# A change to a kernel

A Trainium2 kernel in raw Bass. Each change is traced through the code before it is run; then its result is given, and at the end why.

## The inputs

From the reference program:

~~~python
D_MODEL = 1024
BATCH = 1
SEQ = 256
DEPTH = 2
CHUNK = 64
EPS = 1e-6
SGU_BLOCK = 128
SGU_GROUPS = 8
SGU_WIDTH = D_MODEL // 2
SGU_GDIM = SGU_WIDTH // SGU_GROUPS
GDN_HEADS = 4
GDN_DK = 128
GDN_DV = 128
GDN_CONV = 4
GDN_QK = GDN_HEADS * GDN_DK
GDN_V = GDN_HEADS * GDN_DV
CONV_CH = 2 * GDN_QK + GDN_V
IN_EVEN = 2 * SGU_WIDTH + CONV_CH + GDN_V + 2 * GDN_HEADS
SPLITS_EVEN = (SGU_WIDTH, 2 * SGU_WIDTH, 2 * SGU_WIDTH + CONV_CH,
               2 * SGU_WIDTH + CONV_CH + GDN_V, 2 * SGU_WIDTH + CONV_CH + GDN_V + GDN_HEADS)
MIX_EVEN = SGU_WIDTH + GDN_V
SB_HEADS = 16
SB_DIM = D_MODEL // SB_HEADS
SB_BLOCK = 128
D_FF = 2816
N_EXPERTS = 8
TOP_K = 2
N_EVEN = (DEPTH + 1) // 2
N_ODD = DEPTH // 2
kernel_name = 'hybrid_sgu_gdn_stickbreak_moe_trunk'
~~~

The reference program's inputs, by name, type and shape:

~~~text
x: float32 [1, 256, 1024]
e_norm1: float32 [1, 1024]
e_w_in: float32 [1, 1024, 3080]
e_sgu_ln_g: float32 [1, 512]
e_sgu_ln_b: float32 [1, 512]
e_sgu_w: float32 [1, 8, 128, 128]
e_sgu_b: float32 [1, 8, 128]
e_conv_w: float32 [1, 4, 1536]
e_a_log: float32 [1, 4]
e_dt_bias: float32 [1, 4]
e_o_norm: float32 [1, 128]
e_w_out: float32 [1, 1024, 1024]
e_norm2: float32 [1, 1024]
e_ffn_w1: float32 [1, 1024, 2816]
e_ffn_w3: float32 [1, 1024, 2816]
e_ffn_w2: float32 [1, 2816, 1024]
o_norm1: float32 [1, 1024]
o_w_qkv: float32 [1, 1024, 3072]
o_w_out: float32 [1, 1024, 1024]
o_norm2: float32 [1, 1024]
o_router: float32 [1, 1024, 8]
o_moe_w1: float32 [1, 8, 1024, 2816]
o_moe_w3: float32 [1, 8, 1024, 2816]
o_moe_w2: float32 [1, 8, 2816, 1024]
final_norm: float32 [1024]
~~~

## The kernel

This version passes the check below. Parts that the changes do not touch are left out, as marked.

~~~python
import math
from collections import namedtuple
from contextlib import ExitStack
import concourse.bass as bass
from concourse import mybir
F32 = mybir.dt.float32
F32R = mybir.dt.float32r
I32 = mybir.dt.int32
ALU = mybir.AluOpType
ACT = mybir.ActivationFunctionType
AX = mybir.AxisListType
P = 128
# ... lines 13 to 16 left out
def trunk(nc, x, e_norm1, e_w_in, e_sgu_ln_g, e_sgu_ln_b, e_sgu_w, e_sgu_b, e_conv_w, e_a_log,
          e_dt_bias, e_o_norm, e_w_out, e_norm2, e_ffn_w1, e_ffn_w3, e_ffn_w2, o_norm1, o_w_qkv,
          o_w_out, o_norm2, o_router, o_moe_w1, o_moe_w3, o_moe_w2, final_norm, out):
    SEQ, D = x.shape[1], x.shape[2]
    TILES, DC = SEQ // P, D // P
    SGU_W = e_sgu_ln_g.shape[1]
    G = e_sgu_w.shape[1]
    GD = SGU_W // G
    H = e_a_log.shape[1]
# ... lines 26 to 31 stand in the diff
    FF = e_ffn_w1.shape[2]
    FC = FF // P
    NE = o_router.shape[2]
    CW = 256
    SLOTS, SMALL = P, 64
# ... lines 37 to 42 left out
    R_EVEN, RING, SPLITS = 5, 11, 3
    N_IN, N_OUT, N_QKV = 12, D // CW, 3 * D // CW
    N_QK = 2 * D // CW
    FG = FF // CW
    PER = 3 * FG
    A_OUT, A_FFN = N_IN, N_IN + N_OUT
    A_QKV = A_FFN + PER
# ... lines 50 to 52 left out
    HC = DC // 2
# ... lines 54 to 63 left out
    Z_BANKS, V_BANKS = 4, (4, 5)
# ... lines 65 to 130 left out
        at = slot_of(A_MOE) * DC * CW
# ... lines 132 to 166 left out
        at, spot, behind = (A_MOE % SPLITS) * DC * CW, {}, {}
# ... lines 168 to 197 left out
    with ExitStack() as ctx:
        def sb(name, shape, dt=F32, stack=ctx):
            return stack.enter_context(nc.sbuf_tensor(name, shape, dt))
        def sem(name):
            return ctx.enter_context(nc.semaphore(name))
# ... lines 203 to 205 left out
        xn = sb("xn", [P, TILES, D])
        x_at = nc.sbuf_base
        x_hi = sb("x_hi", [P, DC, SEQ], F32R)
        x_lo = sb("x_lo", [P, DC, SEQ], F32R)
        gain_at = nc.sbuf_base
        gain = sb("gain", [P, 2, D])
        ident = sb("ident", [P, P])
# ... lines 213 to 217 left out
        before = sb("before", [P, P])
        from_at = nc.sbuf_base
        neg_from = sb("neg_from", [P, P])
# ... lines 221 to 227 stand in the diff
        w_ba = sb("w_ba", [P, DC, 2 * H])
        ba_hi = sb("ba_hi", [P, DC, 2 * H], F32R)
        ba_lo = sb("ba_lo", [P, DC, 2 * H], F32R)
        all_hi = sb("all_hi", [P, SPLITS * PIECE], F32R)
# ... lines 232 to 240 left out
        r_small = sb("r_small", [P, 6, TILES])
# ... lines 242 to 257 left out
        rows_raw = kd[:, 0, :]
# ... lines 259 to 278 left out
        w_router = sb("w_router", [P, DC, NE])
# ... lines 280 to 282 left out
        odd = ExitStack()
# ... lines 284 to 289 stand in the diff
        lg = level[:, 0:6, :].rearrange("p a b -> p (a b)").rearrange("p (a n) -> p a n", a=2)
        att_more = gain[:, 0, 0:2 * NZ].rearrange("p (a n) -> p a n", a=2)
        PAIRS = ((0, 2), (1, 3), (4,), (5,), (6,), (7,))
        GROUP = {pr: k for k, prs in enumerate(PAIRS) for pr in prs}
        def pairs_of(t, k):
            prs = PAIRS[k]
            return t[:, prs[0]:prs[-1] + 1:2, :]
# ... lines 297 to 302 stand in the diff
        silu_s = sb("silu_s", [P, TILES, CW])
        h_act = sb("h_act", [P, 2, TILES, CW])
        hT_hi = sb("hT_hi", [P, 2, 2, SEQ], F32R)
# ... lines 306 to 355 left out
        ps = ctx.enter_context(nc.psum_tensor("ps", [P, 8, 512], F32))
        def two(b):
            return ps[:, b:b + 2, :].rearrange("p b n -> p (b n)")
        ld_ba, ld_small, ld_rows, ld_ws, ld_lng, ld_bias, ld_wr = (
            sem(n) for n in ("ld_ba", "ld_small", "ld_rows", "ld_ws", "ld_lng", "ld_bias", "ld_wr"))
        ld_x = [sem("ld_x0"), sem("ld_x1")]
        ld_gain = [sem("ld_gain0"), sem("ld_gain1")]
        ring_in = [sem(f"ring_in{i}") for i in range(ARRIVE)]
        hi_done, lo_done, piece_used = sem("hi_done"), sem("lo_done"), sem("piece_used")
# ... lines 365 to 375 stand in the diff
        conv_done, silu_even = sem("conv_done"), sem("silu_even")
        gc_done, gc_sb, row_done, exp_row_ready = sem("gc_done"), sem("gc_sb"), sem("row_done"), sem("exp_row_ready")
        gcols_act, kbe_scale = sem("gcols_act"), sem("kbe_scale")
        sq_ready, l2_done, rn_ready, qk_ready = sem("sq_ready"), sem("l2_done"), sem("rn_ready"), sem("qk_ready")
        kb_ready, gam_arg, gam_exp, kk_done, attn_ready, lt_ready = (
            sem(n) for n in ("kb_ready", "gam_arg", "gam_exp", "kk_done", "attn_ready", "lt_ready"))
        qd_ready, turn_done, vb_ready, kbe_ready, kd_ready = (
            sem(n) for n in ("qd_ready", "turn_done", "vb_ready", "kbe_ready", "kd_ready"))
        t_done, t_ready, x_done, x_ready, xt_done, xt_ready = (
            sem(n) for n in ("t_done", "t_ready", "x_done", "x_ready", "xt_done", "xt_ready"))
        sol_done, sol_u, sol_w = sem("sol_done"), sem("sol_u"), sem("sol_w")
# ... lines 387 to 391 left out
        gelu_v, ln_var, ln_rstd, v_ready, mix_done, ya_ready = (
            sem(n) for n in ("gelu_v", "ln_var", "ln_rstd", "v_ready", "mix_done", "ya_ready"))
        silu_done, act_ready, hT_done, hTh_ready, hTl_ready = (
            sem(n) for n in ("silu_done", "act_ready", "hT_done", "hTh_ready", "hTl_ready"))
# ... lines 396 to 400 left out
        lgt_done, r_exp, r_d, sel_ready, pos_done, table_ready, items_ready = (
            sem(n) for n in ("lgt_done", "r_exp", "r_d", "sel_ready", "pos_done", "table_ready", "items_ready"))
        prep_col, prep_done, gather_done, back_done, xgh_ready, xgl_ready, back_ready = (
            sem(n) for n in ("prep_col", "prep_done", "gather_done", "back_done", "xgh_ready", "xgl_ready", "back_ready"))
        y_act, y_vec, scat_done, scat_added = sem("y_act"), sem("y_vec"), sem("scat_done"), sem("scat_added")
        raw_used, gated_done, order_ready = sem("raw_used"), sem("gated_done"), sem("order_ready")
        out_ready, out_sem = sem("out_ready"), sem("out_sem")
# ... lines 408 to 411 left out
        V_AT = {1: (1, 0), 3: (1, 1), 5: (2, 0), 6: (2, 1), 7: (3, 0), 9: (3, 1)}
# ... lines 413 to 419 stand in the diff
            else:
# ... lines 421 to 445 left out
        def used(eng, i, n=None):
            eng.wait_ge(piece_used, i + 1 if n is None else n * PER + (i + 1))
# ... lines 448 to 454 left out
        def _(sp):
# ... lines 456 to 518 left out
            def load_item(it, e):
                for p in range(PER):
                    sp.wait_ge(lo_done, sp.snap(it * PER + (A_ITEM + p - RING + 1)))
                    for m, w, rows, cs in item_sources(p, o_moe_w1, o_moe_w3, o_moe_w2):
                        src = w[0][bass.ds(e, 1), rows, cs]
                        if ITEM[p][0] == "up":
                            src = src.rearrange("e (c p) n -> p (e c) n", p=P)
                        else:
                            src = src.rearrange("e p d -> p (e d)")
# ... lines 528 to 536 left out
            for t in range(TILES):
                sp.wait_ge(out_ready, t + 1)
                sp.dma_start(out[0, t * P:(t + 1) * P, :], xn[:, t, :]).then_inc(out_sem, 16)
            sp.wait_ge(out_sem, 16 * TILES)
        @block.gpsimd
        def _(pool):
            own = [0]
            def after(ins):
                own[0] += 1
                ins.then_inc(pool_own, 1)
                pool.wait_ge(pool_own, own[0])
            def keep(t, pattern, base, cm, op=ALU.is_ge, fill=0.0):
# ... lines 549 to 558 stand in the diff
            pool.affine_select(out=ident[:, :], in_=ident[:, :], pattern=[[-1, P]], compare_op=ALU.not_equal, fill=1.0,
                               base=0, channel_multiplier=1).then_inc(ident_ready, 1)
# ... lines 561 to 566 stand in the diff
            pool.memset(ones[:, :], 1.0)
# ... lines 568 to 599 left out
            pool.drain().then_inc(masks_ready, 1)
            pool.wait_ge(ln_var, 1)
# ... lines 602 to 609 stand in the diff
            mask2 = before[:, :].unsqueeze(1).to_broadcast([P, 2, P])
            def diag(t):
                return t.rearrange("p (a n) -> p a n", n=P)[:, 0:3:2, :]
            def mask_sp(i):
                pool.wait_ge(sp_ready, i + 1)
                pool.tensor_tensor(diag(sp_m[:, i % 2]), diag(sp_m[:, i % 2]), mask2, ALU.mult).then_inc(spm_ready, 1)
# ... lines 616 to 619 left out
            for i in range(SB_H + 2):
                if i < SB_H:
                    mask_sp(i)
                if i >= 2:
                    mask_att(i - 2)
            pool.wait_ge(oh_done, SB_H)
            gain_load(4, final_norm)
        @block.scalar
        def _(act):
            own = [0]
            def after(ins):
# ... lines 631 to 652 stand in the diff
                    if i >= SPLITS:
                        used(act, i - SPLITS)
                    slot = slots[i]
                else:
                    slot, turn = (i - A_ITEM) % RING, (i - A_ITEM) // RING
                    act.wait_ge(ring_in[slot], n * PER_SLOT + arrive_end(slot) + 32 * (turn + 1))
                    used(act, i - SPLITS, n)
                act.activation(w_hi[i % SPLITS][:, :], ring[slot][:, :], ACT.Copy).then_inc(hi_done, 1)
            def split_step_hi(st):
                (v, off), = st.pieces
                act.wait_ge(ring_in[arrive_sem(v)], arrive_count(v))
                used(act, SPOT[st.at][1])
# ... lines 665 to 671 stand in the diff
            split_hi(2)
            act.wait_ge(ba_sb, 1)
            act.activation(small[:, 1], ba[:, :, 0:H], ACT.Exp, scale=-1.0).then_inc(gb_act, 1)
            act.wait_ge(ld_small, 32)
            act.activation(small[:, 2, 0, :], small[:, 0, 1, :], ACT.Exp).then_inc(gb_act, 1)
# ... lines 677 to 680 left out
            def copy_conv(i):
# ... lines 682 to 687 left out
                for m in range(2):
                    c = (KCONV - 1) * CONV_C + 2 * i + m
                    ins = act.activation(qkvT[:, 2 * i + m, :], ps[:, i % 4, m * SEQ:(m + 1) * SEQ], ACT.Copy,
                                         scale=colt[:, c:c + 1])
# ... lines 692 to 766 left out
            for b in range(2):
# ... lines 768 to 771 left out
                act.activation(rn[:, hs, :], rn[:, hs, :], ACT.Exp, scale=-0.5).then_inc(on_ready, 1)
            for b in range(2):
                act.wait_ge(yb_ready, b + 1)
# ... lines 775 to 781 stand in the diff
                    for t in range(tiles):
# ... lines 783 to 789 stand in the diff
                        used(act, first + at_down(g - 2), n)
                    act.activation(hT_hi[:, g % 2, :, 0:tiles * P], ps[:, 7 if tiles == 2 else 3, 0:2 * tiles * P].rearrange(
                        "p (j n) -> p j n", j=2), ACT.Copy).then_inc(hTh_ready, 1)
                for p in parts:
# ... lines 794 to 802 left out
                    if p + SPLITS < PER + ahead:
                        split_hi(first + p + SPLITS, n)
# ... lines 805 to 819 stand in the diff
                act.wait_ge(z_done, i + 1)
# ... lines 821 to 825 left out
            def att_part(i):
                act.wait_ge(after_done, i + 1)
                if i >= 4:
                    act.wait_ge(oh_done, i - 3)
# ... lines 830 to 837 stand in the diff
                    used(act, A_WO - 1)
                act.activation(pairs_of(x_hi, k), pair_bank(k), ACT.Copy).then_inc(oh_hi, 1)
            for i in range(SB_H + 2):
# ... lines 841 to 844 left out
                if i in EVAC_AT:
                    evac_v(EVAC_AT.index(i))
                for k in PAIRS_AT.get(i, ()):
                    heads_hi(k)
# ... lines 849 to 865 stand in the diff
                    act.wait_ge(gather_done, 2 * q + b + 1)
                    src = ps[:, gather_bank(q, b), :]
                    if big(q):
                        ins = act.activation(xg_hi[:, 4 * b:4 * b + 4, :], src.rearrange("p (c n) -> p c n", c=4), ACT.Copy)
                    else:
                        ins = act.activation(xg_raw[:, 4 * b:4 * b + 4, :], src[:, 0:4 * SMALL].rearrange("p (c n) -> p c n", c=4),
                                             ACT.Copy)
                    ins.then_inc(xgh_ready, 1)
# ... lines 874 to 879 left out
            def turned_hi(n, parts=range(PARTS)):
                for b in parts:
                    act.wait_ge(hT_done, TURN0 + PARTS * n + b + 1)
                    blocks = turn_blocks(b)
                    src = ps[:, turn_bank(n, b), 0:P * len(blocks)].rearrange("p (j n) -> p j n", n=P)
                    m = m_hi if big(PHASE[n][0]) else m_raw
                    act.activation(m[n % 2][:, blocks[0]:blocks[-1] + 1, :], src, ACT.Copy).then_inc(hTh_ready, 1)
            def finished(q):
                stepped(act, last_step("down", LAST[q]))
                if big(q):
                    ins = act.activation(y_exp[:, 512:D], ps[:, 7, :], ACT.Copy)
                else:
                    ins = act.activation(y_small[SMALL:P, :], ps[SMALL:P, 6, :], ACT.Copy)
# ... lines 893 to 918 left out
            def evac_xg(k):
                for b in range(2):
                    act.wait_ge(gather_done, k * 2 + (2 * NE + b + 1))
                    act.activation(x_hi[:, 4 * b:4 * b + 4, 0:SLOTS], ps[:, 6 + b, :].rearrange("p (c n) -> p c n", c=4),
                                   ACT.Copy).then_inc(xgh_ready, 1)
            act.wait_ge(items_ready, 1)
            n_more = act.value_load(item_i[0:1, 0, 0:1], min_val=0, max_val=7)
            with act.If(n_more > 0):
                used(act, A_ITEM - 1)
                with act.Fori(0, n_more) as it:
                    for p in range(SPLITS):
                        split_hi(A_ITEM + p, it)
# ... lines 931 to 937 stand in the diff
            def norm_turn(k):
# ... lines 939 to 954 stand in the diff
            def project_T(i, bank, parts=range(2), fresh=None):
# ... lines 956 to 980 left out
            def narrow_turn(bank, zT):
                n = zT.shape[0]
                for t in range(TILES):
                    last = pe.transpose(ps[:, bank, t * n:(t + 1) * n], zT[:, t * P:(t + 1) * P], ident[0:n, 0:n])
# ... lines 985 to 992 stand in the diff
            def decay_rows():
# ... lines 994 to 998 left out
                mm(ps[:, 6, U:2 * U], ones[:, :], g, start=True, stop=True).then_inc(gc_done, 1)
# ... lines 1000 to 1173 left out
            def ffn(tiles, first, unit0, group0, x, n=None, between=None, parts=ALL_PARTS, fresh=None):
# ... lines 1175 to 1203 left out
                def down(g):
# ... lines 1205 to 1207 left out
                    for t in range(tiles):
                        tok = slice(t * P, (t + 1) * P)
                        for j in range(2):
                            for hf in range(2):
                                cs = slice(j * D + hf * 512, j * D + (hf + 1) * 512)
# ... lines 1213 to 1230 left out
            norm_turn(1)
            ffn(TILES, A_FFN, 0, 0, (x_hi, x_lo), fresh=1)
# ... lines 1233 to 1241 stand in the diff
                for s, c0, n in ((0, 0, 2 * P), (1, 2 * P, P)):
                    for i in (2 * pr, 2 * pr + 1):
                        rows = slice((i % 2) * SB_D, (i % 2 + 1) * SB_D)
# ... lines 1245 to 1248 left out
            def sums(i):
                pe.wait_ge(spm_ready, i + 1)
                o, sp_i = ps[:, i % Z_BANKS], sp_m[:, i % 2]
                mm(o[:, 0:NZ], neg_from[:, :], sp_i[:, 0:NZ], start=False, stop=True, skip_group_check=True)
# ... lines 1253 to 1259 stand in the diff
                    pe.wait_ge(oh_ready, k - 1)
                o = pair_bank(k)[(i % 2) * SB_D:(i % 2 + 1) * SB_D, PAIRS[k].index(pr)]
                a, dims = att_of(i), slice(i * SB_D, (i + 1) * SB_D)
                mm(o[:, 0:2 * P], v_att[:, 0, dims], a[:, 0:2 * P], start=True, stop=False)
                mm(o[:, P:2 * P], v_att[:, 1, dims], a[:, 2 * P:NZ], start=False, stop=True)\
# ... lines 1265 to 1271 stand in the diff
                pe.wait_ge(oh_ready, GROUP[c] + 1)
                pe.wait_ge(lo_done, i + 1)
                for hf in range(2):
                    cs = slice((c % 2) * D + hf * 512, (c % 2) * D + (hf + 1) * 512)
# ... lines 1276 to 1284 left out
            for i in range(SB_H + 2):
# ... lines 1286 to 1295 left out
                if i in V_AT:
# ... lines 1297 to 1303 stand in the diff
            for c in (6, 7):
# ... lines 1305 to 1313 left out
            mm(o[:, 0:NE], before[:, :], r2[:, 3, 0, :], start=True, stop=True)
            mm(o[:, NE:2 * NE], before[:, :], r2[:, 3, 1, :], start=True, stop=False)
            mm(o[:, NE:2 * NE], ones[:, :], r2[:, 3, 0, :], start=False, stop=True).then_inc(pos_done, 1)
# ... lines 1317 to 1322 stand in the diff
                    for t in range(TILES):
                        at = (c % 4) * n
                        last = mm(ps[:, gather_bank(q, c // 4), at:at + n], xn[:, t, c * P:(c + 1) * P], sel_p[:, t, 0:n],
# ... lines 1326 to 1328 left out
            def turn_up(n, parts=range(PARTS)):
                pe.wait_ge(act_ready, ACT0 + PARTS * (n + 1))
# ... lines 1331 to 1487 left out
        def _(vec):
            own = [0]
            def after(ins):
                own[0] += 1
                ins.then_inc(vec_own, 1)
                vec.wait_ge(vec_own, own[0])
            tt, ts, stt = vec.tensor_tensor, vec.tensor_scalar, vec.scalar_tensor_tensor
            vec.memset(eps_col, EPS)
# ... lines 1496 to 1515 stand in the diff
                tt(w_lo[i % SPLITS][:, :], ring[slot][:, :], w_hi[i % SPLITS][:, :].bitcast(F32),
                   ALU.subtract).then_inc(lo_done, 1)
            def split_step_lo(st):
                (v, off), = st.pieces
                vec.wait_ge(hi_done, A_MOE + st.at + 1)
                tt(unit(all_lo, st), in_ring(WHERE[v][0] + off, st.size), unit(all_hi, st).bitcast(F32),
                   ALU.subtract).then_inc(lo_done, 1)
            def conv(i):
                vec.wait_ge(act_evac, i + 1)
                for k in range(KCONV - 1):
                    for c in (2 * i, 2 * i + 1):
                        w = colt[:, k * CONV_C + c:k * CONV_C + c + 1]
                        ins = stt(qkvT[:, c, :], conv_in[:, c, k:k + SEQ], w, qkvT[:, c, :], ALU.mult, ALU.add)
                    if k < KCONV - 2:
                        after(ins)
# ... lines 1531 to 1543 stand in the diff
            vec.tensor_copy(ba[:, :, :], ps[:, 7, 0:2 * U].rearrange("p (t n) -> p t n", t=TILES)).then_inc(ba_sb, 1)
# ... lines 1545 to 1547 left out
            stt(small[:, 4], small[:, 14], -1.0, small[:, 14], ALU.mult, ALU.max).then_inc(gb_vec, 1)
# ... lines 1549 to 1686 left out
            for b in range(2):
                vec.wait_ge(yh_ready, b + 2)
                ys = slice(4 + 2 * b, 6 + 2 * b)
                tt(x_lo[:, ys, :], yT[:, ys, :], x_hi[:, ys, :].bitcast(F32), ALU.subtract).then_inc(yl_ready, 1)
            def add_banks(k, banks, last_piece):
                for m in range(4):
# ... lines 1693 to 1695 left out
                    if m == 2:
# ... lines 1697 to 1708 stand in the diff
                    for t in range(tiles):
                        bank = 4 + (tiles * g + t) % (tiles + 1)
# ... lines 1711 to 1717 stand in the diff
                       hT_hi[:, g % 2, :, 0:tiles * P].bitcast(F32), ALU.subtract).then_inc(hTl_ready, 1)
                for p in parts:
# ... lines 1720 to 1726 left out
                    if p in extra:
# ... lines 1728 to 1738 stand in the diff
                    vec.wait_ge(after_done, i - 1)
                stt(sp_m[:, i % 2], ps[:, i % Z_BANKS, 0:NZ], 0.0, lg[:, i % 2], ALU.max, ALU.add).then_inc(sp_ready, 1)
            def heads_lo(k):
                vec.wait_ge(oh_hi, k + 1)
                tt(pairs_of(x_lo, k), pair_bank(k), pairs_of(x_hi, k).bitcast(F32), ALU.subtract).then_inc(oh_ready, 1)
            for i in range(SB_H + 2):
# ... lines 1745 to 1747 left out
                    heads_lo(k)
# ... lines 1749 to 1754 stand in the diff
            for b in (-3, -2):
# ... lines 1756 to 1764 stand in the diff
            lgf = logits[:, :, :]
            other = lgf.unsqueeze(2).to_broadcast([P, TILES, NE, NE])
            mine = lgf.rearrange("p t e -> p (t e)").unsqueeze(2).to_broadcast([P, TE, NE])
# ... lines 1768 to 1782 left out
            tt(r2[:, 4], r2[:, 1], lgf, ALU.mult)
# ... lines 1784 to 1789 stand in the diff
            after(vec.tensor_copy(nat[:, 2:4, :], r2[:, 3]))
            def places(q, source=nat):
                n = SLOTS if big(q) else SMALL
                for t in range(TILES):
                    ts(sel_p[:, t, 0:n], iota[:, 0:n], source[:, t, q:q + 1], source[:, 2 + t, q:q + 1], ALU.is_equal,
                       ALU.mult).then_inc(prep_done, 1)
# ... lines 1796 to 1958 left out
            def evac_xg(k):
                for b in range(2):
                    vec.wait_ge(xgh_ready, k * 2 + (2 * NE + b + 1))
                    cs = slice(4 * b, 4 * b + 4)
# ... lines 1963 to 1970 left out
            def add_item(k):
                for m in range(4):
                    t, hf = m // 2, m % 2
                    cs = slice(hf * 512, (hf + 1) * 512)
# ... lines 1975 to 1978 left out
            with vec.If(n_more > 0):
                with vec.Fori(0, n_more) as it:
                    k = vec.value_load(item_i[0:1, 1, bass.ds(it, 1)], min_val=0, max_val=NK - 1)
                    prep_item(it, k)
                    for p in range(SPLITS):
                        split_lo(A_ITEM + p, it)
                    evac_xg(it)
                    evac_back(it)
# ... lines 1987 to 1994 stand in the diff
_OUTS = [((1, 256, 1024), 'float32')]
# ... lines 1996 to 2013 left out
~~~

## The check

Each version is built for the chip and then run in the instruction-level simulator with its race detector on. The run must end, and the outputs must be finite and agree with the reference within bounds. A version can fail by a data race, a semaphore race, a deadlock, NaN or inf, wrong values, a read of memory that it has not written, or a refusal by the build. The simulator fills memory that was never written with NaN and refuses most reads of bytes that still belong to an earlier tile.

## Change 1, to the kernel above

~~~diff
--- before.py
+++ after.py
@@ -26,6 +26,7 @@
     DK = e_o_norm.shape[1]
     KCONV = e_conv_w.shape[1]
     CONV_C = e_conv_w.shape[2] // P
+    N_ROWS = KCONV * CONV_C + 1
     CH = 64
     U = H * TILES
     SB_H, SB_D = 16, 64
@@ -221,7 +222,9 @@
         level_at = nc.sbuf_base
         level = sb("level", [P, LEVELS + 1, P])
         iota = sb("iota", [P, P])
-        colt = sb("colt", [P, KCONV * CONV_C + 1])
+        colt = sb("colt", [P, N_ROWS + 3 * DC])
+        def gain_of(k, c):
+            return colt[:, N_ROWS + DC * (k - 1) + c:N_ROWS + DC * (k - 1) + c + 1]
         stat = sb("stat", [P, 5, 6])
         small = sb("small", [P, 16, TILES, H])
         ba = sb("ba", [P, TILES, 2 * H])
@@ -284,6 +287,7 @@
         NZ = 384
         qT = sb("qT", [P, DC, SEQ], stack=odd)
         kT = sb("kT", [P, DC, SEQ], stack=odd)
+        assert 2 * NZ + SEQ <= D
         sp_m = sb("sp_m", [P, 2, NZ], stack=odd)
         att = sb("att", [P, 2, NZ], stack=odd)
         odd.close()
@@ -297,6 +301,7 @@
         def pair_bank(k):
             n = len(PAIRS[k])
             return ps[:, 6 + PAIRS[k][0] % 2, 0:n * SEQ].rearrange("p (a n) -> p a n", a=n)
+        rstd_row = gain[:, 0, 2 * NZ:2 * NZ + SEQ]
         def att_of(i):
             return att[:, i % 4] if i % 4 < 2 else att_more[:, i % 4 - 2]
         v_att = xn
@@ -365,11 +370,13 @@
         pool_own, act_own, vec_own = sem("pool_own"), sem("act_own"), sem("vec_own")
         consts_ready, pads_ready, ident_ready = sem("consts_ready"), sem("pads_ready"), sem("ident_ready")
         h_ready, rinv_ready, xn_ready, xnT_done = sem("h_ready"), sem("rinv_ready"), sem("xn_ready"), sem("xnT_done")
+        rstd_done, qk_sb = sem("rstd_done"), sem("qk_sb")
         xh_ready, xl_ready, yh_ready, yl_ready = sem("xh_ready"), sem("xl_ready"), sem("yh_ready"), sem("yl_ready")
         bah_ready, bal_ready, wrh_ready, wrl_ready = (
             sem(n) for n in ("bah_ready", "bal_ready", "wrh_ready", "wrl_ready"))
         act_evac, oh_hi = sem("act_evac"), sem("oh_hi")
         rows_done, colt_ready, ba_done = sem("rows_done"), sem("colt_ready"), sem("ba_done")
+        wr_ready = sem("wr_ready")
         wsT_done, wsT_ready = sem("wsT_done"), sem("wsT_ready")
         masks_ready = sem("masks_ready")
         ba_sb, gb_act, gb_vec, g_ready = sem("ba_sb"), sem("gb_act"), sem("gb_vec"), sem("g_ready")
@@ -413,7 +420,14 @@
         ROWS_AT = {11: 0, 12: 1, 13: 2, 14: 3, 15: 4, 16: 5}
         EVAC_AT = (1, 5, 8, 11)
         PAIRS_AT = {11: (0, 1), 13: (2,), 15: (3,), 17: (4,)}
-        XT_BANKS = ((0, 1, 2, 3),) * 3 + ((2, 3, 6, 7),)
+        XT_BANKS = ((0, 1, 2, 3), (2, 3, 6, 7), (4, 5, 6, 7), (2, 3, 6, 7))
+        X_ORDER = (0, 2, 1, 4, 3, 6, 5, 7)
+        def x_count(k, c):
+            if k in (1, 2):
+                return 4 + DC * (k - 1) + X_ORDER.index(c) + 1
+            return (4 + 2 * DC if k else 0) + c // 2 + 1
+        def x_piece(k, c):
+            return ps[:, XT_BANKS[k][c // 2], (c % 2) * SEQ:(c % 2 + 1) * SEQ]
         def stepped(eng, st):
             if st.big:
                 eng.wait_ge(piece_used, A_MOE + st.at + 1)
@@ -549,10 +563,6 @@
                 after(pool.affine_select(out=t, in_=t, pattern=pattern, compare_op=op, fill=fill, base=base,
                                          channel_multiplier=cm))
             def gain_load(k, g):
-                if k >= 2:
-                    pool.wait_ge(xn_ready, TILES * (k - 1))
-                if k == 1:
-                    pool.wait_ge(v_ready, TILES)
                 pool.dma_start(gain[:, k % 2, :], g.partition_broadcast(P)).then_inc(ld_gain[k % 2], 16)
             gain_load(0, e_norm1[0])
             after(pool.memset(ident[:, :], 0.0))
@@ -561,6 +571,9 @@
             pool.dma_start(w_ba[:, :, :], e_w_in[0][:, BA0:BA0 + 2 * H].rearrange("(c p) n -> p c n", p=P)).then_inc(ld_ba, 16)
             pool.dma_start(rows_raw[0:KCONV * CONV_C, :], e_conv_w[0].rearrange("k (c p) -> (k c) p", p=P)).then_inc(ld_rows, 16)
             pool.dma_start(rows_raw[KCONV * CONV_C:KCONV * CONV_C + 1, :], e_o_norm).then_inc(ld_rows, 16)
+            for k, g in enumerate((e_norm2, o_norm1, o_norm2)):
+                pool.dma_start(rows_raw[N_ROWS + DC * k:N_ROWS + DC * (k + 1), :], g[0].rearrange("(c p) -> c p", p=P))\
+                    .then_inc(ld_rows, 16)
             pool.dma_start(small[:, 0, 0, :], e_dt_bias[0].partition_broadcast(P)).then_inc(ld_small, 16)
             pool.dma_start(small[:, 0, 1, :], e_a_log[0].partition_broadcast(P)).then_inc(ld_small, 16)
             pool.memset(conv_in[:, :, 0:KCONV - 1], 0.0).then_inc(pads_ready, 1)
@@ -602,8 +615,7 @@
             after(pool.tensor_scalar(stat_ln[:, 0, :], mv[:, :, 1], EPS, None, ALU.add))
             pool.tensor_tensor(stat_ln[:, 1, :], stat_ln[:, 0, :], const[:, 3:4].to_broadcast([P, TILES]), ALU.pow)\
                 .then_inc(ln_rstd, 1)
-            gain_load(1, e_norm2[0])
-            gain_load(2, o_norm1[0])
+            pool.wait_ge(v_ready, TILES)
             gain_load(3, o_norm2[0])
             used(pool, A_FFN - 1)
             pool.dma_start(w_router[:, :, :], o_router[0].rearrange("(c p) e -> p c e", p=P)).then_inc(ld_wr, 16)
@@ -631,22 +643,27 @@
                 own[0] += 1
                 ins.then_inc(act_own, 1)
                 act.wait_ge(act_own, own[0])
-            def norm(k, transposed=True, between=None):
+            def inverse_rms(k):
                 for t in range(TILES):
                     if k:
-                        act.wait_ge(h_ready, TILES * (k - 1) + t + 1)
+                        act.wait_ge(h_ready, 4 * (k - 1) + 2 * t + 2)
                     else:
                         act.wait_ge(ld_x[t], 16)
                     after(act.activation(xn[:, t, :], h[:, t, :], ACT.Square, accum_out=stat[:, k, t:t + 1]))
                     after(act.activation(stat[:, k, 2 + t:3 + t], stat[:, k, t:t + 1], ACT.Ln, scale=1.0 / D, bias=eps_col))
                     act.activation(stat[:, k, 4 + t:5 + t], stat[:, k, 2 + t:3 + t], ACT.Exp, scale=-0.5).then_inc(rinv_ready, 1)
-                if between is not None:
-                    between()
-                if transposed:
-                    for b in range(4):
-                        act.wait_ge(xnT_done, 4 * k + b + 1)
-                        act.activation(x_hi[:, 2 * b:2 * b + 2, :], ps[:, XT_BANKS[k][b], :].rearrange("p (c n) -> p c n", c=2),
-                                       ACT.Copy).then_inc(xh_ready, 1)
+            def x_evac(k):
+                if k in (1, 2):
+                    for s, c in enumerate(X_ORDER):
+                        act.wait_ge(xnT_done, 4 * k + c // 2 + 1)
+                        if s >= 2:
+                            act.wait_ge(xl_ready, x_count(k, X_ORDER[s - 2]))
+                        act.activation(x_hi[:, c, :], x_piece(k, c), ACT.Copy, scale=gain_of(k, c)).then_inc(xh_ready, 1)
+                    return
+                for b in range(4):
+                    act.wait_ge(xnT_done, 4 * k + b + 1)
+                    act.activation(x_hi[:, 2 * b:2 * b + 2, :], ps[:, XT_BANKS[k][b], :].rearrange("p (c n) -> p c n", c=2),
+                                   ACT.Copy).then_inc(xh_ready, 1)
             def split_hi(i, n=None):
                 if n is None:
                     act.wait_ge(ring_in[slots[i]], arrivals(i))
@@ -665,7 +682,9 @@
                 act.activation(unit(all_hi, st), in_ring(WHERE[v][0] + off, st.size), ACT.Copy).then_inc(hi_done, 1)
             act.wait_ge(vec_own, 1)
             act.preload_act_table_set(EXP_LN)
-            norm(0, between=lambda: split_hi(0))
+            inverse_rms(0)
+            split_hi(0)
+            x_evac(0)
             split_hi(1)
             act.wait_ge(ld_ba, 16)
             act.activation(ba_hi[:, :, :], w_ba[:, :, :], ACT.Copy).then_inc(bah_ready, 1)
@@ -775,7 +794,9 @@
                 act.activation(x_hi[:, 4 + 2 * b:6 + 2 * b, :], yT[:, 4 + 2 * b:6 + 2 * b, :], ACT.Copy).then_inc(yh_ready, 1)
             for i in (15, 16, 17):
                 split_hi(i)
-            norm(1, between=lambda: split_hi(18))
+            x_evac(1)
+            split_hi(18)
+            inverse_rms(1)
             def ffn(tiles, first, unit0, group0, ahead, n=None, parts=ALL_PARTS, extra={}):
                 def silu(g):
                     used(act, first + at_up(g, 1), n)
@@ -783,7 +804,8 @@
                         bank = 4 + (tiles * g + t) % (tiles + 1)
                         if tiles * g + t >= 1 or n is not None:
                             act.wait_ge(act_ready, count(n, FG, unit0 + tiles * (g - 1) + t + 1))
-                        act.activation(silu_s[:, t, :], ps[:, bank, 0:CW], ACT.Silu).then_inc(silu_done, 1)
+                        act.activation(silu_s[:, t, :], ps[:, bank, 0:CW], ACT.Silu,
+                                       scale=1.0 if n is not None else stat[:, 1, 4 + t:5 + t]).then_inc(silu_done, 1)
                 def turned(g):
                     act.wait_ge(hT_done, count(n, FG, group0 + g + 1))
                     if g >= 2:
@@ -805,15 +827,10 @@
             act.preload_act_table(ACT.Silu)
             ffn(TILES, A_FFN, 0, 0, SPLITS - 1)
             act.preload_act_table_set(EXP_LN)
-            norm(2, between=lambda: split_hi(A_QKV + SPLITS - 1))
+            x_evac(2)
+            split_hi(A_QKV + SPLITS - 1)
+            inverse_rms(2)
             for i in range(N_QK):
-                used(act, A_QKV + i)
-                src = ps[:, i % 4, :].rearrange("p (c n) -> p c n", c=2)
-                if i < 4:
-                    ins = act.activation(qT[:, 2 * i:2 * i + 2, :], src, ACT.Copy, scale=float(SB_D) ** -0.5)
-                else:
-                    ins = act.activation(kT[:, 2 * i - 8:2 * i - 6, :], src, ACT.Copy)
-                ins.then_inc(act_evac, 1)
                 split_hi(A_QKV + i + SPLITS)
             def log_part(i):
                 z = ps[:, i % Z_BANKS, 0:NZ]
@@ -830,8 +847,10 @@
                 act.activation(att_of(i), ps[:, i % Z_BANKS, 0:NZ], ACT.Exp).then_inc(att_exp, 1)
             def evac_v(j):
                 used(act, A_QKV + N_QK + j)
-                act.activation(v_att[:, :, j * CW:(j + 1) * CW], ps[:, V_BANKS[j % 2], :].rearrange("p (t n) -> p t n", t=TILES),
-                               ACT.Copy).then_inc(act_evac, 1)
+                for t in range(TILES):
+                    ins = act.activation(v_att[:, t, j * CW:(j + 1) * CW], ps[:, V_BANKS[j % 2], t * CW:(t + 1) * CW], ACT.Copy,
+                                         scale=stat[:, 2, 4 + t:5 + t])
+                ins.then_inc(act_evac, 1)
             def heads_hi(k):
                 act.wait_ge(oh_done, 2 * PAIRS[k][-1] + 2)
                 if k == 0:
@@ -849,17 +868,20 @@
                 if i in EVAC_AT:
                     split_hi(A_QKV + N_QK + EVAC_AT.index(i) + SPLITS)
             heads_hi(len(PAIRS) - 1)
-            act.wait_ge(ld_wr, 16)
+            act.wait_ge(wr_ready, 1)
             act.activation(wr_hi[:, :, :], w_router[:, :, :], ACT.Copy).then_inc(wrh_ready, 1)
             split_hi(A_MOE - 1)
             for b in (-3, -2):
                 for s in BEHIND.get(b, ()):
                     split_step_hi(STEPS[s])
-            norm(3)
+            x_evac(3)
+            inverse_rms(3)
             for s in BEHIND[-1]:
                 split_step_hi(STEPS[s])
             act.wait_ge(r_d, 1)
-            act.activation(r_small[:, 1], r_small[:, 0], ACT.Exp).then_inc(r_exp, 1)
+            for t in range(TILES):
+                ins = act.activation(r_small[:, 1, t:t + 1], r_small[:, 0, t:t + 1], ACT.Exp, scale=stat[:, 3, 4 + t:5 + t])
+            ins.then_inc(r_exp, 1)
             act.preload_act_table(ACT.Silu)
             def gathered(q):
                 for b in range(2):
@@ -931,7 +953,7 @@
                     evac_xg(it)
                     ffn(1, A_ITEM, ACT1, TURN1, 0, it, ALL_PARTS, {PER - 1: lambda: evac_y(it)})
             act.preload_act_table_set(EXP_LN)
-            norm(4, False)
+            inverse_rms(4)
         @block.tensor
         def _(pe):
             mm = pe.matmul
@@ -939,16 +961,18 @@
                 if k == 0:
                     pe.wait_ge(ident_ready, 1)
                 for t in range(TILES):
-                    pe.wait_ge(xn_ready, TILES * k + t + 1)
-                    for b in range(4):
-                        for c in (2 * b, 2 * b + 1):
-                            at = (c % 2) * SEQ + t * P
-                            last = pe.transpose(ps[:, XT_BANKS[k][b], at:at + P], xn[:, t, c * P:(c + 1) * P], ident[:, :])
-                        if t == TILES - 1:
+                    if k == 0:
+                        pe.wait_ge(xn_ready, t + 1)
+                    for c in range(DC):
+                        if k and c % HC == 0:
+                            pe.wait_ge(h_ready, 4 * (k - 1) + 2 * t + c // HC + 1)
+                        src = h if k else xn
+                        last = pe.transpose(x_piece(k, c)[:, t * P:(t + 1) * P], src[:, t, c * P:(c + 1) * P], ident[:, :])
+                        if t == TILES - 1 and c % 2:
                             last.then_inc(xnT_done, 1)
             def x_part(k, c):
-                if k is not None and c % 2 == 0:
-                    pe.wait_ge(xl_ready, 4 * k + c // 2 + 1)
+                if k is not None and (c % 2 == 0 or k in (1, 2)):
+                    pe.wait_ge(xl_ready, x_count(k, c))
             def piece(i, **dims):
                 pe.wait_ge(lo_done, i + 1)
                 return [w[i % SPLITS][:, :].rearrange("p (c n) -> p c n", c=DC) for w in (w_hi, w_lo)]
@@ -985,8 +1009,8 @@
                 return last
             norm_turn(0)
             project_T(0, 0, fresh=0)
-            n_rows = KCONV * CONV_C + 1
-            pe.wait_ge(ld_rows, 32)
+            n_rows = N_ROWS + 3 * DC
+            pe.wait_ge(ld_rows, 80)
             pe.transpose(ps[:, 6, 0:n_rows], rows_raw[0:n_rows, :], ident[0:n_rows, 0:n_rows]).then_inc(rows_done, 1)
             pe.wait_ge(bal_ready, 1)
             narrow(7, ba_hi, ba_lo).then_inc(ba_done, 1)
@@ -1233,9 +1257,15 @@
             norm_turn(2)
             for i in range(N_QK):
                 if i >= 4:
-                    pe.wait_ge(act_evac, 12 + i - 3)
+                    pe.wait_ge(qk_sb, i - 3)
                 project_T(A_QKV + i, i % 4, fresh=2 if i == 0 else None)
-            pe.wait_ge(act_evac, 12 + N_QK)
+                if i == 1:
+                    pe.wait_ge(rinv_ready, 3 * TILES)
+                    for t in range(TILES):
+                        last = mm(ps[:, 4, t * P:(t + 1) * P], stat[:, 2, 4 + t:5 + t].to_broadcast([P, P]), ident[:, :],
+                                  start=True, stop=True)
+                    last.then_inc(rstd_done, 1)
+            pe.wait_ge(qk_sb, N_QK)
             def scores(pr):
                 if pr >= 2:
                     pe.wait_ge(att_exp, 2 * pr - 2)
@@ -1253,7 +1283,7 @@
                 mm(o[:, P:2 * P], neg_ones[:, :], sp_i[:, 2 * P:NZ], start=False, stop=True, skip_group_check=True).then_inc(after_done, 1)
             def head_o(i):
                 pe.wait_ge(att_ready, i + 1)
-                pe.wait_ge(act_evac, 12 + N_QK + i // (CW // SB_D) + 1)
+                pe.wait_ge(act_evac, 12 + i // (CW // SB_D) + 1)
                 pr = i // 2
                 k = GROUP[pr]
                 if k >= 2:
@@ -1265,7 +1295,7 @@
                     .then_inc(oh_done, 1)
             def project_v(j, t):
                 if j >= 2 and t == 0:
-                    pe.wait_ge(act_evac, 12 + N_QK + j - 1)
+                    pe.wait_ge(act_evac, 12 + j - 1)
                 project_N(A_QKV + N_QK + j, V_BANKS[j % 2], [t])
             def rows_of(c, t):
                 tok, i = slice(t * P, (t + 1) * P), A_WO + c // 2
@@ -1297,7 +1327,7 @@
                     project_v(*V_AT[i])
                 if i in ROWS_AT:
                     if ROWS_AT[i] == 0:
-                        pe.wait_ge(act_evac, 12 + N_QK + N_QKV - N_QK)
+                        pe.wait_ge(act_evac, 12 + N_QKV - N_QK)
                     rows_of(ROWS_AT[i], 0)
             for c in (2, 3, 4, 5):
                 rows_of(c, 1)
@@ -1317,6 +1347,8 @@
             mm(ps[:, 5, 0:NE], ones[:, :], r2[:, 3, 0, :], start=True, stop=False)
             mm(ps[:, 5, 0:NE], ones[:, :], r2[:, 3, 1, :], start=False, stop=True).then_inc(pos_done, 1)
             def gather(q):
+                if q == 0:
+                    pe.wait_ge(xn_ready, 2 * TILES)
                 n = SLOTS if big(q) else SMALL
                 pe.wait_ge(prep_done, TILES * (q + 1))
                 for c in range(DC):
@@ -1496,20 +1528,24 @@
             vec.memset(one_col, 1.0)
             vec.memset(const[:, 3:4], -0.5)
             after(vec.memset(qscale_col, -0.5 * math.log(DK)))
-            def norm(k, last=False, between=None):
-                vec.wait_ge(ld_gain[k % 2], 16 * (k // 2 + 1))
-                for t in range(TILES):
-                    vec.wait_ge(rinv_ready, TILES * k + t + 1)
-                    stt(xn[:, t, :], h[:, t, :], stat[:, k, 4 + t:5 + t], gain[:, k % 2, :], ALU.mult, ALU.mult)\
-                        .then_inc(out_ready if last else xn_ready, 1)
-                if between is not None:
-                    between()
-                if not last:
-                    for b in range(4):
-                        vec.wait_ge(xh_ready, 4 * k + b + 1)
-                        cs = slice(2 * b, 2 * b + 2)
-                        tt(x_lo[:, cs, :], ps[:, XT_BANKS[k][b], :].rearrange("p (c n) -> p c n", c=2), x_hi[:, cs, :].bitcast(F32),
-                           ALU.subtract).then_inc(xl_ready, 1)
+            def normalise(k, t):
+                if t == 0:
+                    vec.wait_ge(ld_gain[k % 2], 32 if k == 4 else 16)
+                vec.wait_ge(rinv_ready, TILES * k + t + 1)
+                stt(xn[:, t, :], h[:, t, :], stat[:, k, 4 + t:5 + t], gain[:, k % 2, :], ALU.mult, ALU.mult)\
+                    .then_inc(out_ready if k == 4 else xn_ready, 1)
+            def x_rest(k):
+                if k in (1, 2):
+                    for c in X_ORDER:
+                        vec.wait_ge(xh_ready, x_count(k, c))
+                        stt(x_lo[:, c, :], x_piece(k, c), gain_of(k, c), x_hi[:, c, :].bitcast(F32), ALU.mult, ALU.subtract)\
+                            .then_inc(xl_ready, 1)
+                    return
+                for b in range(4):
+                    vec.wait_ge(xh_ready, x_count(k, 2 * b))
+                    cs = slice(2 * b, 2 * b + 2)
+                    tt(x_lo[:, cs, :], ps[:, XT_BANKS[k][b], :].rearrange("p (c n) -> p c n", c=2), x_hi[:, cs, :].bitcast(F32),
+                       ALU.subtract).then_inc(xl_ready, 1)
             def split_lo(i, n=None):
                 vec.wait_ge(hi_done, count(n, PER, i + 1))
                 slot = slots[i] if n is None else (i - A_ITEM) % RING
@@ -1531,13 +1567,16 @@
                 ins.then_inc(conv_done, 1)
             for t in range(TILES):
                 vec.wait_ge(ld_x[t], 16)
-            norm(0, between=lambda: split_lo(0))
+            for t in range(TILES):
+                normalise(0, t)
+            split_lo(0)
+            x_rest(0)
             split_lo(1)
             vec.wait_ge(bah_ready, 1)
             tt(ba_lo[:, :, :], w_ba[:, :, :], ba_hi[:, :, :].bitcast(F32), ALU.subtract).then_inc(bal_ready, 1)
             split_lo(2)
             vec.wait_ge(rows_done, 1)
-            vec.tensor_copy(colt[:, 0:KCONV * CONV_C + 1], ps[:, 6, 0:KCONV * CONV_C + 1]).then_inc(colt_ready, 1)
+            vec.tensor_copy(colt[:, :], ps[:, 6, 0:N_ROWS + 3 * DC]).then_inc(colt_ready, 1)
             vec.wait_ge(ba_done, 1)
             vec.tensor_copy(ba_T, ps[0:2 * H, 7, 0:SEQ]).then_inc(baT_ready, 1)
             vec.wait_ge(ba_done, 2)
@@ -1697,12 +1736,11 @@
                         used(vec, last_piece)
                     cs = slice(hf * 512, (hf + 1) * 512)
                     ins = tt(h[:, t, cs], h[:, t, cs], ps[:, banks[m], :], ALU.add)
-                    if hf:
-                        ins.then_inc(h_ready, 1)
+                    ins.then_inc(h_ready, 1)
             for i in (15, 16, 17):
                 split_lo(i)
             add_banks(0, OUT_BANKS, A_FFN - 1)
-            norm(1)
+            x_rest(1)
             split_lo(18)
             def ffn(tiles, first, unit0, group0, ahead, n=None, parts=ALL_PARTS, extra={}):
                 def multiply(g):
@@ -1711,7 +1749,12 @@
                         vec.wait_ge(silu_done, count(n, FG, unit0 + tiles * g + t + 1))
                         if t == 0 and g >= 2:
                             vec.wait_ge(hT_done, count(n, FG, group0 + g - 1))
-                        tt(h_act[:, g % 2, t, :], silu_s[:, t, :], ps[:, bank, CW:2 * CW], ALU.mult).then_inc(act_ready, 1)
+                        if n is None:
+                            ins = stt(h_act[:, g % 2, t, :], ps[:, bank, CW:2 * CW], stat[:, 1, 4 + t:5 + t], silu_s[:, t, :],
+                                      ALU.mult, ALU.mult)
+                        else:
+                            ins = tt(h_act[:, g % 2, t, :], silu_s[:, t, :], ps[:, bank, CW:2 * CW], ALU.mult)
+                        ins.then_inc(act_ready, 1)
                 def turned(g):
                     vec.wait_ge(hTh_ready, count(n, FG, group0 + g + 1))
                     tt(hT_lo[:, g % 2, :, 0:tiles * P], ps[:, 7 if tiles == 2 else 3, 0:2 * tiles * P].rearrange("p (j n) -> p j n", j=2),
@@ -1728,11 +1771,25 @@
                         extra[p]()
                     if p + SPLITS < PER + ahead:
                         split_lo(first + p + SPLITS, n)
+            vec.wait_ge(rinv_ready, 2 * TILES)
             ffn(TILES, A_FFN, 0, 0, SPLITS - 1)
             add_banks(1, range(4), A_QKV - 1)
-            norm(2)
-            for i in range(A_QKV + SPLITS - 1, A_QKV + N_QK + SPLITS):
-                split_lo(i)
+            x_rest(2)
+            split_lo(A_QKV + SPLITS - 1)
+            split_lo(A_QKV + SPLITS)
+            vec.wait_ge(rstd_done, 1)
+            after(vec.tensor_copy(rstd_row, ps[:, 4, 0:SEQ]))
+            rstd_2 = rstd_row.unsqueeze(1).to_broadcast([P, 2, SEQ])
+            for i in range(N_QK):
+                used(vec, A_QKV + i)
+                src = ps[:, i % 4, :].rearrange("p (c n) -> p c n", c=2)
+                if i < 4:
+                    ins = stt(qT[:, 2 * i:2 * i + 2, :], src, float(SB_D) ** -0.5, rstd_2, ALU.mult, ALU.mult)
+                else:
+                    ins = tt(kT[:, 2 * i - 8:2 * i - 6, :], src, rstd_2, ALU.mult)
+                ins.then_inc(qk_sb, 1)
+                if i + 1 < N_QK:
+                    split_lo(A_QKV + i + 1 + SPLITS)
             def softplus(i):
                 vec.wait_ge(log_ready, i + 1)
                 if i >= 2:
@@ -1749,6 +1806,9 @@
                 if i in EVAC_AT:
                     split_lo(A_QKV + N_QK + EVAC_AT.index(i) + SPLITS)
             heads_lo(len(PAIRS) - 1)
+            vec.wait_ge(ld_wr, 16)
+            tt(w_router[:, :, :], w_router[:, :, :], colt[:, N_ROWS + 2 * DC:N_ROWS + 3 * DC].unsqueeze(2).to_broadcast([P, DC, NE]),
+               ALU.mult).then_inc(wr_ready, 1)
             vec.wait_ge(wrh_ready, 1)
             tt(wr_lo[:, :, :], w_router[:, :, :], wr_hi[:, :, :].bitcast(F32), ALU.subtract).then_inc(wrl_ready, 1)
             split_lo(A_MOE - 1)
@@ -1756,9 +1816,10 @@
                 for s in BEHIND.get(b, ()):
                     split_step_lo(STEPS[s])
             add_banks(2, ATT_OUT_BANKS, A_MOE - 1)
-            norm(3)
+            x_rest(3)
             vec.wait_ge(lgt_done, 1)
             vec.tensor_copy(logits_T, ps[0:NE, 0, 0:SEQ]).then_inc(lgT_ready, 1)
+            normalise(3, 0)
             vec.wait_ge(lgt_done, 2)
             after(vec.tensor_copy(logits[:, :, :].rearrange("p t e -> p (t e)"), ps[:, 0, 0:TILES * NE]))
             TE = TILES * NE
@@ -1784,6 +1845,7 @@
             after(tt(r2[:, 5], r2[:, 2], lgf, ALU.mult))
             after(tt(r2[:, 4], r2[:, 5], r2[:, 4], ALU.subtract))
             vec.tensor_reduce(r_small[:, 0], r2[:, 4], AX.X, ALU.add).then_inc(r_d, 1)
+            normalise(3, 1)
             vec.wait_ge(sel_ready, 1)
             vec.wait_ge(pos_done, 1)
             vec.tensor_copy(nat[:, 0:2, :].rearrange("p t e -> p (t e)"), ps[:, 7, 0:2 * NE])
@@ -1987,8 +2049,9 @@
                     ffn(1, A_ITEM, ACT1, TURN1, 0, it, ALL_PARTS, {PER - 1: lambda: evac_y(it)})
                     add_item(it)
             vec.wait_ge(items_ready, 1)
-            vec.drain().then_inc(h_ready, TILES)
-            norm(4, True)
+            vec.drain().then_inc(h_ready, 2 * TILES)
+            for t in range(TILES):
+                normalise(4, t)
 _INS = ['x', 'e_norm1', 'e_w_in', 'e_sgu_ln_g', 'e_sgu_ln_b', 'e_sgu_w', 'e_sgu_b', 'e_conv_w', 'e_a_log',
         'e_dt_bias', 'e_o_norm', 'e_w_out', 'e_norm2', 'e_ffn_w1', 'e_ffn_w3', 'e_ffn_w2', 'o_norm1', 'o_w_qkv',
         'o_w_out', 'o_norm2', 'o_router', 'o_moe_w1', 'o_moe_w3', 'o_moe_w2', 'final_norm']
~~~

### Trace

1. The hunks, in order.
- N_ROWS = 4*12+1 = 49. `colt` grows to 49+24 = 73 columns, and `gain_of` is added.
- `rstd_row` is gain[:, 0, 768:1024].
- New semaphores: `rstd_done`, `qk_sb`, `wr_ready`.
- XT_BANKS now differs for phases 1 and 2. `X_ORDER`, `x_count` and `x_piece` are added.
- Pool: waits leave `gain_load`, loads 1 and 2 go, and three row DMAs come in.
- Scalar: `norm` splits into `inverse_rms` and `x_evac`. silu, `evac_v` and `r_exp` take a scale from `stat`. The q/k evacuation leaves.
- Tensor: `norm_turn` reads h, an rstd broadcast matmul enters bank 4, and `act_evac` counts change.
- Vector: `normalise` and `x_rest`, `h_ready` per half tile, q/k evacuation, router scaling, final drain count.

2. Row loads. Rows 0-47, 48, 49-56, 57-64 and 65-72 come from five DMAs, 5*16 = 80, and the tensor queue does `pe.wait_ge(ld_rows, 80)`. The transpose gives 73 columns in bank 6 from 73 partitions. The copy into `colt[:, :]` has 73 columns. Each gain vector is 1024 = 8 rows of 128. All bytes are written before they are read. SBUF growth is 96 bytes per partition.

3. Gain slots. Slot 1 receives only load 3, so `ld_gain[1]` reaches 16, which `normalise(3, 0)` awaits. `pool.wait_ge(v_ready, TILES)` keeps the guard that load 1 had. Slot 0 receives loads 0 and 4, so 32 at k=4. Could load 4 overwrite `rstd_row` in use? It waits for `oh_done` 16. Those heads follow `pe.wait_ge(qk_sb, N_QK)`, so every read is finished.

4. h_ready. Each `add_banks` gives 4, so the values are 4, 8, 12, and the drain adds 4 to make 16. `inverse_rms(k)` waits for 4(k-1)+2t+2: 2, 4 at k=1 and 14, 16 at k=4. The tensor queue waits for 4(k-1)+2t+c//4+1: 1 to 4 at k=1 and 9 to 12 at k=3. All are reachable.

5. x counts. Phase 0 gives 1-4, phase 1 gives 5-12, phase 2 gives 13-20, phase 3 gives 21-24. `x_count(1, 1)` is 4+2+1 = 7, and piece 1 is third in `X_ORDER`. `x_count(3, 0)` = 21. `x_part` now waits for every c in phases 1 and 2, as the interleaved order needs.

6. Do Scalar and Vector meet in one bank? The Trainium skill's PSUM page says two readers in one bank and quadrant collide. The bank indices along `X_ORDER` are 0,1,0,2,1,3,2,3. Scalar at step s has waited for Vector's step s-2, so Vector can only be at s-1, and neighbours always differ. In phase 3, piece pair b+1 against b also differs.

7. Transposes can now begin while `add_banks` still reads. Phase 2 adds banks 0-3 and transposes into 4-7. The ffn readers of 4-6 and 7 ended before the last down product, through `act_ready` and `hTl_ready`. Phases 1 and 3 use 2,3,6,7; the values of OUT_BANKS and ATT_OUT_BANKS are on omitted lines. The heads' use of 6,7 ended with `oh_ready`. Nothing printed shows an overlap.

8. WAR on x_hi: Scalar writes it after `xnT_done`, which the tensor queue raises after all earlier matmuls that read x_hi. MATMULs complete in program order by the skill, so this holds.

9. QKV phase, A_QKV = 49. Vector splits 51 and 52, then awaits `rstd_done`. The tensor queue reaches that after i=1, needing pieces 49 and 50, split in the ffn, plus `rinv_ready` 6. Scalar's `inverse_rms(2)` comes after `split_hi(51)`, which needs piece 51 loaded and piece 48 used. At i=4 the tensor queue needs `qk_sb` 1 and piece 53, and Vector supplies both in its trip i=0. The last trip, i=7, splits nothing; i=6 splits 59. The former range also ended at 59. No cycle.

10. The matmul: lhsT[k,m] = rstd[k], rhs = identity, so out[m,n] = rstd[n], the row needed. Its bank 4 was freed when piece 0 waited for all `xl_ready` to 20. The second start clears bits, not data. `after(...)` orders the copy before its reads. Each `stt` has one PSUM input and one SBUF input. (z*0.125)*rstd is right.

11. Value counts: `act_evac` 12+j+1. For j=2 the wait is 13; the head's wait is 12+i//4+1; ROWS_AT waits for 16. All match 12 + 4 evacuations. `evac_v` reads `stat` that Scalar wrote itself, but it waits for a piece that the tensor queue finished after `rinv_ready` 6.

12. Same-engine reads of `stat` elsewhere. silu(g=0,t=0) reads stat[:,1,4]; the later `after` on tile 1's Square and Ln, on a strict FIFO, covers it. For t=1 it waits for `act_ready` 1, and Vector had awaited `rinv_ready` 4. Closed.

13. `r_exp` at t=1 reads stat[:,3,5]. Scalar waits for `r_d`, and Vector had waited visibly only for `rinv_ready` 7 before it. Between stand the `BEHIND[-1]` splits raising `hi_done`; where Vector consumes those is omitted. Several activations and a cross-engine wait separate the write and the read, so the operand is not an immediately preceding result. The printed lines do not establish a race, though this remains the least guarded spot.

14. Router: `w_router` is scaled after `ld_wr`, Scalar waits for `wr_ready`, and Vector re-reads after `wrh_ready`. Raw logits lack rstd, a positive row factor, so the top two are unchanged, and exp(scale*diff) restores it. `gather(0)` waits for `xn_ready` 4 = two from phase 0 plus two from phase 3.

15. xn as scratch: `inverse_rms(3)` overwrites v_att after `xnT_done` of phase 3, hence after all heads. `normalise(3, t)` waits for its own rinv. Ffn gating is silu(rstd*a)*(rstd*b), right; the item path keeps 1.0.

16. Forecast: counts, order and algebra agree. The riskiest new access is the staggered PSUM read of phases 1 and 2, closed by `act.wait_ge(xl_ready, x_count(k, X_ORDER[s - 2]))`. What doubt remains lies in the `r_exp` scale and the unseen bank tuples.

Verdict before the run: it passes the check (chance of passing: 70 in 100).

### Result

The version failed with a data race.

~~~text
RaceCondition: Single-core race (core 0)
READ(stat) without proper synchronization with prior op WRITE(stat) which is Activation instruction #116, but this READ is only synchronized with Activation instructions through #115.
Prior Instruction I-2447 : ACT Activation wait:S[act_own]>=13 out=[dt.float32@stat_set+11:[[30, 128], [1, 1]]] in=[dt.float32@stat_set+9:[[30, 128], [1, 1]], 0, -0.5, 0] func=ActivationFunctionType.Exp  update:S[rinv_ready]++1
Current Instruction I-2455 : ACT Activation wait:S[act_ready]>=0 out=[dt.float32@silu_s_set+256:[[512, 128], [1, 256]]] in=[dt.float32@ps_set+2560:[[4096, 128], [1, 256]], 0, dt.float32@stat_set+11:[[30, 128], [1, 1]], 0] func=ActivationFunctionType.Silu  update:S[silu_done]++1
~~~

## Why change 1 failed

Another version passed the same check. Against the failing version (the hunks that bear on the fault; 5 others are left out):

~~~diff
--- before.py
+++ after.py
@@ -652,6 +652,7 @@
                     after(act.activation(xn[:, t, :], h[:, t, :], ACT.Square, accum_out=stat[:, k, t:t + 1]))
                     after(act.activation(stat[:, k, 2 + t:3 + t], stat[:, k, t:t + 1], ACT.Ln, scale=1.0 / D, bias=eps_col))
                     act.activation(stat[:, k, 4 + t:5 + t], stat[:, k, 2 + t:3 + t], ACT.Exp, scale=-0.5).then_inc(rinv_ready, 1)
+                act.wait_ge(rinv_ready, TILES * (k + 1))
             def x_evac(k):
                 if k in (1, 2):
                     for s, c in enumerate(X_ORDER):
~~~

`stat` has 6 columns per phase, so `stat_set+11` is `stat[:, 1, 5]`: the last `Exp` of `inverse_rms(1)`, I-2447. It increments `rinv_ready`, but Scalar never waits on it. The change makes Scalar itself read that column as the `scale` of `ACT.Silu`. I-2455 is `silu(0)` with t=1: bank 4+(0+1)%3 = 5, hence `ps_set+2560`. Its wait asks for `act_ready` at unit0 + tiles*(g-1) + t + 1 = 0-2+1+1 = 0, as printed: `S[act_ready]>=0`. That orders nothing. Vector's `vec.wait_ge(rinv_ready, 2 * TILES)` gates `act_ready` 1, which this Silu does not await. The earlier `after` waits cover only through #115.

In the earlier kernel only Vector used the result, after waiting on `rinv_ready`.

The repair adds `act.wait_ge(rinv_ready, TILES * (k + 1))`, 4 here, on the producing instruction's own increment; it is a real cure. The rule, from the message: a same-engine read needs a completed write, covered by a wait or an explicit drain. The Trainium skill measured stale scalar operands only between consecutive instructions, and says one intervening Vector instruction removes it. Here the t=0 Silu and a table preload intervene, so harm on a chip is not settled; not run.

The trace in hindsight. Step 12 went wrong. It visited the right read, then closed it with "For t=1 it waits for `act_ready` 1". Putting tiles=2, g=0, t=1 into `unit0 + tiles * (g - 1) + t + 1` gives 0, a wait already met at the start, so Vector's wait on `rinv_ready` 4 never reached this Silu. The formula is printed in the diff.

Step 13 was also closed too easily. `r_d` is raised after `normalise(3, 0)`, which awaits `rinv_ready` 7, while the `Exp` for `stat[:, 3, 5]` makes it 8. The printed lines show no wait covering that read, and "several activations" between are no ordering for the checker. It is likely a second instance, unless the omitted place of Vector's `BEHIND[-1]` splits orders it; the same added wait covers it in the passing version.

Step 11 holds: the tensor queue's `pe.wait_ge(rinv_ready, 3 * TILES)` precedes the pieces that `evac_v` awaits.

To carry over. When a change makes an engine read, as a scale operand, what it wrote itself, find the wait that covers the last write, and evaluate its count for the first trip; a count of 0 orders nothing.
